# A change to a kernel

A Trainium2 kernel in Tile. Each change is traced through the code before it is run; then its result is given, and at the end why.

## The inputs

From the reference program:

~~~python
D_MODEL = 1024
BATCH = 1
SEQ = 512
DEPTH = 1
HEAD_DIM = 64
NSA_HEADS = 8
NSA_KV_HEADS = 2
SWA_HEADS = 8
SWA_KV_HEADS = 2
N_HEADS = NSA_HEADS + SWA_HEADS
MIX_WIDTH = N_HEADS * HEAD_DIM
CMP_LEN = 32
CMP_STRIDE = 16
CMP_HIDDEN = 128
SEL_LEN = 64
N_SEL = 16
NSA_WINDOW = 512
NSA_Q_BLOCK = 64
SWA_WINDOW = 128
SWA_Q_BLOCK = 128
D_FF = 2816
CONV_W = 3
PLE_DIM = 256
RMS_EPS = 1e-6
NEG_INF = -1e30
FORCE_BONUS = 1e6
NSA_Q_W = NSA_HEADS * HEAD_DIM
NSA_KV_W = NSA_KV_HEADS * HEAD_DIM
NSA_GATE_W = 3 * NSA_HEADS
SWA_Q_W = SWA_HEADS * HEAD_DIM
SWA_KV_W = SWA_KV_HEADS * HEAD_DIM
IN_SPLITS = [NSA_Q_W] + [NSA_KV_W] * 6 + [NSA_GATE_W, SWA_Q_W, SWA_KV_W, SWA_KV_W]
IN_WIDTH = sum(IN_SPLITS)
IN_SPLIT_POINTS = [int(v) for v in np.cumsum(IN_SPLITS)[:-1]]
kernel_name = 'hybrid_nsa_swa_sink_convffn_block'
_drawn_inputs = setup_inputs
def setup_inputs(seed: int = 0) -> dict:
    key = jax.random.key(seed)
    ks = jax.random.split(key, 24)
    f32 = jnp.float32
    L = DEPTH
    def nrm(k, shape, scale):
        return jax.random.normal(k, shape, f32) * scale
    def gain(k):
        return 1.0 + 0.02 * jax.random.normal(k, (L, D_MODEL), f32)
    return {
        'x': nrm(ks[0], (BATCH, SEQ, D_MODEL), 1.0),
        'p': nrm(ks[1], (DEPTH, BATCH, SEQ, PLE_DIM), 1.0),
        'attn_pre_g': gain(ks[2]),
        'w_in': nrm(ks[3], (L, D_MODEL, IN_WIDTH), D_MODEL ** -0.5),
        'cmp_pe_k': nrm(ks[4], (L, CMP_LEN, HEAD_DIM), 0.02),
        'cmp_w1_k': nrm(ks[5], (L, CMP_LEN * HEAD_DIM, CMP_HIDDEN), (CMP_LEN * HEAD_DIM) ** -0.5),
        'cmp_w2_k': nrm(ks[6], (L, CMP_HIDDEN, HEAD_DIM), CMP_HIDDEN ** -0.5),
        'cmp_pe_v': nrm(ks[7], (L, CMP_LEN, HEAD_DIM), 0.02),
        'cmp_w1_v': nrm(ks[8], (L, CMP_LEN * HEAD_DIM, CMP_HIDDEN), (CMP_LEN * HEAD_DIM) ** -0.5),
        'cmp_w2_v': nrm(ks[9], (L, CMP_HIDDEN, HEAD_DIM), CMP_HIDDEN ** -0.5),
        'sinks': nrm(ks[10], (L, SWA_HEADS), 1.0),
        'w_o': nrm(ks[11], (L, MIX_WIDTH, D_MODEL), MIX_WIDTH ** -0.5),
        'attn_post_g': gain(ks[12]),
        'mlp_pre_g': gain(ks[13]),
        'w_gate_up': nrm(ks[14], (L, D_MODEL, 2 * D_FF), D_MODEL ** -0.5),
        'conv_w': nrm(ks[15], (L, CONV_W, D_FF), CONV_W ** -0.5),
        'conv_b': nrm(ks[16], (L, D_FF), 0.01),
        'w_down': nrm(ks[17], (L, D_FF, D_MODEL), D_FF ** -0.5),
        'mlp_post_g': gain(ks[18]),
        'w_ple': nrm(ks[19], (L, PLE_DIM, D_MODEL), PLE_DIM ** -0.5),
        'w_ple_gate': nrm(ks[20], (L, D_MODEL, D_MODEL), D_MODEL ** -0.5),
    }
def setup_inputs(seed=0):
    import zlib
    import numpy as np
    out = dict(_drawn_inputs(seed))
    spreads = {}
    factors = {'cmp_pe_k': 8.0,
     'cmp_pe_v': 6.058,
     'attn_post_g': 3.629,
     'mlp_pre_g': 3.42,
     'conv_b': 23.411,
     'mlp_post_g': 18.652}
    for name, (base, spread) in spreads.items():
        noise = np.random.default_rng([zlib.crc32(name.encode()), seed]).standard_normal(out[name].shape)
        drawn = base * np.exp(spread * noise) if base else spread * noise
        out[name] = __import__('jax').numpy.asarray(drawn.astype(out[name].dtype))
    for name, factor in factors.items():
        out[name] = (out[name] * factor).astype(out[name].dtype)
    return out
~~~

## The kernel

This version passes the check below.

~~~python
from contextlib import contextmanager
import numpy as np
import concourse.bass as bass
import concourse.tile as tile
from concourse import mybir
F32 = mybir.dt.float32
F32R = mybir.dt.float32r
I32 = mybir.dt.int32
AF = mybir.ActivationFunctionType
ALU = mybir.AluOpType
P = 128
T = 512
D = 1024
KC = D // P
NFF = 22
NQT = T // P
HD = 64
NCMP = 32
EPS = 1e-6
BIG = 1e34
SLOPES = [float(np.float32(2.0 ** (-(h + 1) / 2.0))) for h in range(16)]
C_GPRE, C_GPOST, C_GMLP, C_GMPOST = 0, 8, 16, 24
C_CW = 32
C_CB = C_CW + 3 * NFF
C_SINK = C_CB + NFF
C_PEK = C_SINK + 8
C_PEV = C_PEK + 16
NCOL = C_PEV + 16
URGENT = -100000
FILL = 100000
LATE = 200000
SLOTS = {"u": 23, "kn": 4, "p": 6, "pt": 3, "tt": 2}
YTAG = ["u"] * 11 + ["p"] * 6 + ["kn"] * 3 + ["pt"] * 2
TCARGS = dict(schedule_with_timeline_sim=True)
FILL_STEP = 650.0
RATES = [0.5, 0.5, 0.7, 0.7]
class Block:
    def __init__(self, tc, io, ctx):
        self.tc = tc
        self.nc = tc.nc
        self.io = io
        en = ctx.enter_context
        self.cp = en(tc.tile_pool(name="const", bufs=1))
        self.up = en(tc.tile_pool(name="u", bufs=1))
        self.wrp = en(tc.tile_pool(name="wr", bufs=2))
        self.whp = en(tc.tile_pool(name="wh", bufs=3))
        self.rp = en(tc.tile_pool(name="rb", bufs=2))
        self.sp = en(tc.tile_pool(name="s", bufs=4))
        self.tp = en(tc.tile_pool(name="tiny", bufs=2))
        self.pp = en(tc.tile_pool(name="ps", bufs=1, space=bass.MemoryType.PSUM))
        self.n = 0
        self.phase = "x"
        self.mark = {}
        self.fillers = []
        self.credit = 0.0
        self.rate = 1.0
        self.last = None
        self.pinned = None
    @contextmanager
    def prio(self, base):
        tc = self.tc
        keep = tc.cur_priority
        tc.cur_priority = max(base, self.mark.get(base, base))
        yield
        self.mark[base] = tc.cur_priority
        tc.cur_priority = keep
    def nm(self, s):
        self.n += 1
        return f"{self.phase}_{s}_{self.n}"
    def u(self, shape, dtype=F32, tag="u"):
        return self.up.tile(shape, dtype, tag=tag, name=self.nm("u"), bufs=SLOTS[tag])
    def s(self, shape, dtype=F32, tag="s"):
        return self.sp.tile(shape, dtype, tag=tag, name=self.nm("s"), bufs={"s": 4, "as": 2}[tag])
    def tiny(self, shape, tag, dtype=F32, bufs=2):
        return self.tp.tile(shape, dtype, tag=tag, name=self.nm(tag), bufs=bufs)
    def ps(self, tag):
        bufs = {"mm": 2, "s": 3, "t": 2, "o": 1}[tag]
        return self.pp.tile([P, T], F32, tag=tag, name=self.nm("ps" + tag), bufs=bufs)
    ROT = ["mm", "s", "t", "mm", "s", "t", "s", "o"]
    def weight(self, src, n=1024, hi="act", lo="dve"):
        nc = self.nc
        raw = self.wrp.tile([P, n], F32, tag="wr", name=self.nm("wr"))
        nc.sync.dma_start(raw, src)
        wt = self.whp.tile([P, 2, n], F32R, tag="wh", name=self.nm("wh"))
        if hi == "act":
            nc.scalar.activation(wt[:, 0, :], raw, AF.Copy)
        elif hi == "dve":
            nc.vector.tensor_copy(wt[:, 0, :], raw)
        else:
            nc.gpsimd.tensor_scalar(wt[:, 0, :], raw, 1.0, 1.0, op0=ALU.mult, op1=ALU.mult)
        eng = nc.vector if lo == "dve" else nc.gpsimd
        eng.tensor_sub(wt[:, 1, :], raw, wt[:, 0, :].bitcast(F32))
        return wt
    def mm3(self, ps, wt, off, x, start, stop):
        mm = self.nc.tensor.matmul
        hi = wt[:, 0, off : off + P]
        lo = wt[:, 1, off : off + P]
        self.pin(mm(ps, hi, x[:, 0, :], start=start, stop=False))
        mm(ps, hi, x[:, 1, :], start=False, stop=False)
        mm(ps, lo, x[:, 0, :], start=False, stop=stop)
    def pin(self, r):
        if self.pinned is not None:
            self.tc.add_manual_dep(r.ins, self.pinned.name, mybir.DependencyInfo(
                mybir.DependencyClass.NoSync, mybir.DependencyReason.DATA), reason="filler")
    def gemm_steps(self, ps, wt, xs, start=True, stop=True):
        n = len(xs)
        for i, x in enumerate(xs):
            self.mm3(ps, wt, i * P, x, start and i == 0, stop and i == n - 1)
            yield
    def gemm(self, *a, **k):
        for _ in self.gemm_steps(*a, **k):
            pass
    def fill(self, ns):
        self.credit += ns * self.rate
        while self.credit > 0 and self.fillers:
            self.credit -= FILL_STEP
            self.fill_step()
    def fill_step(self):
        phase, self.phase = self.phase, "fill"
        self.pinned = self.last
        try:
            next(self.fillers[0])
        except StopIteration:
            self.fillers.pop(0)
        self.pinned = None
        self.phase = phase
    def drain(self, gen):
        while any(f is gen for f in self.fillers):
            self.fill_step()
    def att(self, r):
        self.last = r.ins
        return r
    def rstd(self, acc, cname):
        with self.prio(URGENT):
            return self.rstd_(acc, cname)
    def rstd_(self, acc, cname):
        nc = self.nc
        ps = self.ps("t")
        for tb in range(NQT):
            nc.tensor.matmul(ps[:, tb : tb + 1], acc[:, tb * P : (tb + 1) * P], self.ones, start=True, stop=True)
        v = self.tiny([P, NQT], "rv")
        nc.vector.tensor_scalar(v, ps[:, 0:NQT], 1.0 / D, EPS, op0=ALU.mult, op1=ALU.add)
        sh = self.tiny([P, NQT], "rsh", I32)
        nc.vector.tensor_scalar(sh, v.bitcast(I32), 1, None, op0=ALU.logical_shift_right)
        y = self.cp.tile([P, NQT], F32, name=cname + "c")
        nc.vector.tensor_scalar(y.bitcast(I32), sh, -1.0, float(0x5F3759DF), op0=ALU.mult, op1=ALU.add)
        t = self.tiny([P, NQT], "rt")
        h = self.tiny([P, NQT], "rh")
        nc.vector.tensor_scalar(h, v, -0.5, None, op0=ALU.mult)
        for _ in range(3):
            nc.vector.tensor_mul(t, y, y)
            nc.vector.tensor_mul(t, t, h)
            nc.vector.scalar_tensor_tensor(y, t, 1.5, y, op0=ALU.add, op1=ALU.mult)
        pb = self.ps("t")
        for tb in range(NQT):
            nc.tensor.transpose(pb[:, tb * P : (tb + 1) * P], y[:, tb : tb + 1].broadcast_to([P, P]), self.ident)
        rb = self.rp.tile([P, T], F32, tag="rb", name=cname + "b")
        nc.vector.tensor_copy(rb, pb)
        return y, rb
    def square_acc(self, acc, src, first):
        nc = self.nc
        if first:
            nc.scalar.activation(acc, src, AF.Square)
        else:
            sq = self.s([P, T])
            nc.scalar.activation(sq, src, AF.Square)
            nc.vector.tensor_add(acc, acc, sq)
    def load_late(self, dst, src):
        self.tc.keep_in_program_order(self.nc.sync.dma_start(dst, src))
    def move(self, dst, src):
        self.nc.sync.dma_start(dst.bitcast(F32), src.bitcast(F32))
    def consts(self):
        nc, cp = self.nc, self.cp
        self.cols = cp.tile([P, NCOL], F32, name="cols")
        nc.scalar.dma_start(self.cols, self.io["cols"])
        self.ones = cp.tile([P, 1], F32, name="ones")
        nc.gpsimd.memset(self.ones, 1.0)
        self.ident = cp.tile([P, P], F32, name="ident")
        nc.gpsimd.memset(self.ident, 1.0)
        nc.gpsimd.affine_select(out=self.ident, in_=self.ident, compare_op=ALU.is_equal, fill=0.0, base=0,
                                pattern=[[-1, P]], channel_multiplier=1)
    def col(self, i):
        return self.cols[:, i : i + 1]
    def bias_tables(self):
        self.phase = "biastables"
        nc = self.nc
        fr = nc.gpsimd.to_reg(BIG)
        it = self.s([P, T], I32)
        nc.gpsimd.iota(it, pattern=[[-1, T]], base=T - P, channel_multiplier=1)
        dist = self.u([P, 7 * P])
        self.dist = dist[:, :T]
        nc.vector.tensor_copy(self.dist, it)
        nc.gpsimd.affine_select(out=self.dist, in_=self.dist, compare_op=ALU.is_ge, fill=fr, base=T - P,
                                pattern=[[-1, T]], channel_multiplier=1)
        self.dist_w = dist[:, T : 6 * P]
        nc.gpsimd.affine_select(out=self.dist_w, in_=self.dist[:, T - 2 * P :], compare_op=ALU.is_ge, fill=fr, base=-1,
                                pattern=[[1, 2 * P]], channel_multiplier=-1)
        ic = self.s([P, NQT, NCMP], I32)
        nc.gpsimd.iota(ic, pattern=[[P, NQT], [-16, NCMP]], base=-31, channel_multiplier=1)
        self.dist_c = dist[:, 6 * P :].rearrange("p (t n) -> p t n", n=NCMP)
        nc.vector.tensor_copy(self.dist_c, ic)
        nc.gpsimd.affine_select(out=self.dist_c, in_=self.dist_c, compare_op=ALU.is_ge, fill=fr, base=-31,
                                pattern=[[P, NQT], [-16, NCMP]], channel_multiplier=1)
        self.rowok = self.cp.tile([P, 1], F32, name="rowok")
        nc.gpsimd.affine_select(out=self.rowok, in_=self.ones, compare_op=ALU.is_ge, fill=0.0, base=-31,
                                pattern=[[0, 1]], channel_multiplier=1)
        self.nsink = self.cp.tile([P, 8], F32, name="nsink")
        nc.vector.tensor_scalar(self.nsink, self.cols[:, C_SINK : C_SINK + 8], -1.0, None, op0=ALU.mult)
        self.qscale = self.cp.tile([P, 8], F32, name="qscale")
        for h in range(16):
            sl = SLOPES[8 + h if h < 8 else h - 8]
            nc.gpsimd.memset(self.qscale[h % 2 * 64 : h % 2 * 64 + 64, h // 2 : h // 2 + 1], -(HD ** -0.5) / sl)
    def load_x(self):
        self.phase = "loadx"
        nc = self.nc
        self.xg = []
        self.wv = []
        acc = self.s([P, T])
        for c in range(KC):
            if c % 2 == 0:
                x2 = self.u([P, 2, T], F32, "p")
            xt = x2[:, c % 2, :]
            nc.sync.dma_start(xt, self.io["xT"][:, c, :])
            self.wv.append(self.weight(self.io["wv"][c], 408))
            g = self.u([P, 2, T], F32R)
            nc.scalar.activation(g[:, 0, :], xt, AF.Copy, scale=self.col(C_GPRE + c))
            nc.vector.scalar_tensor_tensor(g[:, 1, :], xt, self.col(C_GPRE + c), g[:, 0, :].bitcast(F32),
                                           op0=ALU.mult, op1=ALU.subtract)
            self.square_acc(acc, xt, c == 0)
            self.xg.append(g)
        self.xacc = acc
    def v_natural(self):
        self.phase = "vnatural"
        nc = self.nc
        NV = 408
        pv = [self.ps(t) for t in ("s", "s", "s", "o")]
        for c in range(KC):
            x = self.xg[c]
            hi, lo = self.wv[c][:, 0, :], self.wv[c][:, 1, :]
            for tb in range(NQT):
                ts = slice(tb * P, (tb + 1) * P)
                o = pv[tb][:, :NV]
                nc.tensor.matmul(o, x[:, 0, ts], hi, start=c == 0, stop=False)
                nc.tensor.matmul(o, x[:, 0, ts], lo, start=False, stop=False)
                nc.tensor.matmul(o, x[:, 1, ts], hi, start=False, stop=c == KC - 1)
        self.r1c, self.r1b = self.rstd(self.xacc, "r1")
        self.vs = []
        self.gate = self.cp.tile([P, NQT, 24], F32, name="gate")
        for tb in range(NQT):
            v = self.s([P, T])
            nc.scalar.activation(v[:, :NV], pv[tb][:, :NV], AF.Copy, scale=self.r1c[:, tb : tb + 1])
            vt = self.u([P, 6, 2, HD], F32R)
            vv = v[:, : 6 * HD].rearrange("p (k d) -> p k d", k=6)
            nc.vector.tensor_copy(vt[:, :, 0, :], vv)
            nc.vector.tensor_sub(vt[:, :, 1, :], vv, vt[:, :, 0, :].bitcast(F32))
            self.vs.append(vt)
            e = self.tiny([P, 24], "ge")
            nc.scalar.activation(e, v[:, 6 * HD : NV], AF.Exp, scale=-1.0)
            nc.vector.tensor_scalar(e, e, 1.0, None, op0=ALU.add)
            nc.vector.reciprocal(self.gate[:, tb, :], e)
    def proj_weight(self, f, lo="dve"):
        return self.weight(self.io["win"][f], lo=lo)
    def proj(self, wt, f=None):
        nc = self.nc
        ps = self.ps("mm")
        yield from self.gemm_steps(ps, wt, self.xg)
        v = self.s([P, T])
        if f is None:
            nc.vector.tensor_mul(v, ps, self.r1b)
        else:
            nc.vector.scalar_tensor_tensor(v, ps, self.qscale[:, f : f + 1], self.r1b, op0=ALU.mult, op1=ALU.mult)
        t = self.u([P, 2, T], F32R, "tt")
        nc.scalar.activation(t[:, 0, :], v, AF.Copy)
        nc.vector.tensor_sub(t[:, 1, :], v, t[:, 0, :].bitcast(F32))
        return t
    def proj_q(self, wt, f):
        t = yield from self.proj(wt, f)
        q = self.u([P, 2, T], F32R)
        self.move(q[0:64, 0, :], t[0:64, 0, :])
        self.move(q[64:128, 0, :], t[0:64, 1, :])
        self.move(q[0:64, 1, :], t[64:128, 1, :])
        self.move(q[64:128, 1, :], t[64:128, 0, :])
        self.q[f] = q
    def proj_k(self, wt, dst):
        t = yield from self.proj(wt)
        for g in range(2):
            for part in range(2):
                d = dst(g, part)
                for half in range(2):
                    self.move(d[half * 64 : half * 64 + 64, :], t[g * 64 : g * 64 + 64, part, :])
    def compress_in(self, w, c_pe):
        self.phase = "compress"
        self.phase = "compress"
        nc = self.nc
        wt = self.weight(w)
        ps = self.ps("mm")
        self.gemm(ps, wt, self.xg)
        NX = 66
        xf = self.s([P, KC, NX])
        pv = ps.rearrange("p (s c j) -> p s c j", c=KC, j=2)
        rv = self.r1b.rearrange("p (s c j) -> p s c j", c=KC, j=2)
        for g in range(2):
            gs = slice(g * 64, g * 64 + 64)
            for j in range(2):
                o = xf[j * 64 : j * 64 + 64, :, g * 32 : g * 32 + 32].rearrange("p c s -> p s c")
                nc.vector.tensor_mul(o, pv[gs, :, :, j], rv[gs, :, :, j])
        nc.vector.tensor_copy(xf[:, :, 64:66], self.cols[:, c_pe : c_pe + 16].rearrange("p (c j) -> p c j", j=2))
        xs = self.u([P, 2, T], F32R, "pt")
        xs2 = self.u([P, 2, T], F32R, "p")
        hi = xs.rearrange("p a t -> p (a t)")[:, : KC * NX].rearrange("p (c n) -> p c n", n=NX)
        lo = xs2.rearrange("p a t -> p (a t)")[:, : KC * NX].rearrange("p (c n) -> p c n", n=NX)
        nc.scalar.activation(hi, xf, AF.Copy)
        nc.vector.tensor_sub(lo, xf, hi.bitcast(F32))
        return hi, lo
    def compress(self, hi, lo, w1):
        self.phase = "compress"
        nc = self.nc
        NX = 66
        ps2 = self.ps("s")
        o = ps2[:NX, :256]
        for half in range(2):
            w1t = self.weight(w1[half])
            for cc in range(4):
                c = half * 4 + cc
                wh, wl = w1t[:, 0, cc * 256 : cc * 256 + 256], w1t[:, 1, cc * 256 : cc * 256 + 256]
                nc.tensor.matmul(o, hi[:, c, :], wh, start=c == 0, stop=False)
                nc.tensor.matmul(o, hi[:, c, :], wl, start=False, stop=False)
                nc.tensor.matmul(o, lo[:, c, :], wh, start=False, stop=c == KC - 1)
        rs = self.s([P, 256])
        nc.scalar.activation(rs[:NX], o, AF.Copy)
        pt = self.ps("t")
        nc.tensor.transpose(pt[:, 0:NX], rs[:NX, 0:128], self.ident[:NX, :NX])
        nc.tensor.transpose(pt[:, 128 : 128 + NX], rs[:NX, 128:256], self.ident[:NX, :NX])
        ab = self.s([P, 2, NX])
        nc.scalar.activation(ab, pt[:, 0:256].rearrange("p (a n) -> p a n", a=2)[:, :, :NX], AF.Copy)
        b = self.tiny([P, 1], "pb")
        nc.vector.tensor_add(b, ab[:, 0, 64:65], ab[:, 1, 65:66])
        h = self.tiny([P, 2, 31], "hpre", bufs=2)
        nc.vector.scalar_tensor_tensor(
            h, ab[:, 0, 0:64].rearrange("p (g n) -> p g n", g=2)[:, :, 0:31], b,
            ab[:, 1, 0:64].rearrange("p (g n) -> p g n", g=2)[:, :, 1:32], op0=ALU.add, op1=ALU.add)
        return h
    def compress_out(self, hk, hv):
        self.phase = "compressout"
        nc = self.nc
        w2 = self.cp.tile([P, 3 * HD], F32, name="w2")
        nc.sync.dma_start(w2, self.io["w2"])
        gk = self.tiny([P, 2, 31], "gk", bufs=1)
        gv = self.tiny([P, 2, 31], "gv", bufs=1)
        nc.scalar.activation(gk, hk, AF.Gelu_apprx_tanh)
        nc.scalar.activation(gv, hv, AF.Gelu_apprx_tanh)
        pk = self.ps("s")
        o = pk[:, 0:62].rearrange("p (g n) -> p g n", g=2)
        nc.tensor.matmul(o, w2[:, 0:128], gk, start=True, stop=True)
        for g in range(2):
            nc.tensor.matmul(pk[0:31, 128 + 64 * g : 192 + 64 * g], gv[:, g, :], w2[:, 128:192], start=True, stop=True)
        for g in range(2):
            z = [self.kn[g][i][:, 31:32] for i in range(2)]
            for a in z:
                nc.vector.memset(a.bitcast(F32), 0.0)
            hi, lo = self.kn[g][0][:, 0:31], self.kn[g][1][:, 0:31]
            nc.vector.tensor_scalar(hi, o[:, g, :], 1.0, None, op0=ALU.mult)
            nc.vector.tensor_sub(lo, o[:, g, :], hi.bitcast(F32))
        self.vc = self.cp.tile([NCMP, 2, 2, HD], F32R, name="vc")
        nc.vector.memset(self.vc.bitcast(F32), 0.0)
        pv = pk[0:31, 128:256].rearrange("p (g d) -> p g d", g=2)
        nc.vector.tensor_copy(self.vc[0:31, :, 0, :], pv)
        nc.vector.tensor_sub(self.vc[0:31, :, 1, :], pv, self.vc[0:31, :, 0, :].bitcast(F32))
    def transpose_split(self, srcs, rows=P):
        nc = self.nc
        pt = self.ps("t")
        for r, src in enumerate(srcs):
            self.att(nc.tensor.transpose(pt[:rows, r * P : (r + 1) * P], src, self.ident))
        t = self.u([P, 2, T], F32R, "pt")
        nc.scalar.activation(t[:rows, 0, :], pt[:rows], AF.Copy)
        nc.vector.tensor_sub(t[:rows, 1, :], pt[:rows], t[:rows, 0, :].bitcast(F32))
        return t
    def put_out(self, po, mix, qt):
        nc = self.nc
        up = self.s([P, T], F32, "as")
        nc.scalar.activation(up[0:64, :], po[64:128, :], AF.Copy)
        of = self.s([P, 2, P], F32, "as")
        pr = po[0:64, :].rearrange("p (c e q) -> p c e q", c=2, e=2)
        ur = up[0:64, :].rearrange("p (c e q) -> p c e q", c=2, e=2)
        for e in range(2):
            nc.vector.tensor_add(of[e * 64 : e * 64 + 64], pr[:, :, e, :], ur[:, :, e, :])
        ts = slice(qt * P, (qt + 1) * P)
        nc.scalar.activation(mix[0][:, :, ts], of, AF.Copy)
        nc.vector.tensor_sub(mix[1][:, :, ts], of, mix[0][:, :, ts].bitcast(F32))
    def scale_rows(self, ap, col):
        self.nc.gpsimd.tensor_scalar(ap, ap, col, 1.0, op0=ALU.mult, op1=ALU.mult)
    def pv(self, blocks, mix, qt):
        nc = self.nc
        po = self.ps("o")
        n = len(blocks)
        def product(i, t, rows, v):
            self.att(nc.tensor.matmul(po, v, t[:rows, 0, :], start=i == 0, stop=False))
            self.att(nc.tensor.matmul(po, v, t[:rows, 1, :], start=False, stop=i == n - 1))
        late = None
        for i, (srcs, rows, v) in enumerate(blocks):
            t = self.transpose_split(srcs, rows)
            if late is not None:
                product(*late)
            late = (i, t, rows, v)
            yield 602
        product(*late)
        self.put_out(po, mix, qt)
        yield 1000
    def score(self, ps, o, lhs, kh, kl):
        self.att(self.nc.tensor.matmul(o, lhs, kh, start=True, stop=False))
        self.att(self.nc.tensor.matmul(o, lhs, kl, start=False, stop=True))
    def swa_scores(self, u):
        self.phase = "swa"
        nc = self.nc
        g, qt = u["g"], u["qt"]
        kh, kl = self.ks
        n = P if qt == 0 else 2 * P
        k0 = 0 if qt == 0 else (qt - 1) * P
        b0 = P if qt == 0 else 0
        p = self.u([P, 4, 2 * P], F32, "p")
        nm = self.tiny([P, 4], "nm")
        for r in range(4):
            if r % 2 == 0:
                ps = self.ps("s")
            o = ps[:, r % 2 * 256 : r % 2 * 256 + 256]
            self.score(ps, o, self.q[4 + 2 * g + r // 2][:, r % 2, qt * P : (qt + 1) * P],
                       kh[:, g, k0 : k0 + 256], kl[:, g, k0 : k0 + 256])
            nc.vector.tensor_tensor_reduce(p[:, r, :n], o[:, :n], self.dist_w[:, b0:], op0=ALU.add, op1=ALU.min,
                                           scale=SLOPES[4 * g + r], scalar=3e38, accum_out=nm[:, r : r + 1])
            yield 70 + n
        ns = self.nsink[:, 4 * g : 4 * g + 4]
        nm2 = self.tiny([P, 4], "nm2")
        nc.vector.tensor_tensor(nm2, nm, ns, op=ALU.min)
        es = self.tiny([P, 4], "es")
        nc.vector.tensor_sub(es, nm2, ns)
        nc.scalar.activation(es, es, AF.Exp)
        sm = self.tiny([P, 4], "sm")
        for r in range(4):
            nc.scalar.activation(p[:, r, :n], p[:, r, :n], AF.Exp, bias=nm2[:, r : r + 1], scale=-1.0,
                                 accum_out=sm[:, r : r + 1])
        rc = self.tiny([P, 4], "rc")
        nc.vector.tensor_add(rc, sm, es)
        nc.vector.reciprocal(rc, rc)
        for r in range(4):
            self.scale_rows(p[:, r, :n], rc[:, r : r + 1])
        yield 400
        u["blocks"] = [
            ([p[:, r, b * P : (b + 1) * P] for r in range(4)], P,
             self.vs[k0 // P + b][:, 4 + g].rearrange("p a d -> p (a d)"))
            for b in range(n // P)
        ]
    def nsa_scores(self, u):
        self.phase = "nsa"
        nc = self.nc
        g, qt = u["g"], u["qt"]
        kh, kl = self.kn[g]
        n = (qt + 1) * P
        nm = self.tiny([P, 4, 3], "nnm")
        sm = self.tiny([P, 4, 3], "nsm")
        rc = self.tiny([P, 4, 3], "nrc")
        pc = self.tiny([P, 4, NCMP], "pc")
        pr = []
        per = max(1, 1024 // (2 * n))
        def scores(lhs, k0, w):
            ps = self.ps("s")
            self.score(ps, ps[:, :w], lhs, kh[:, k0 : k0 + w], kl[:, k0 : k0 + w])
            return ps
        def soft(dst, src, dist, r, b):
            nc.vector.tensor_tensor_reduce(dst, src, dist, op0=ALU.add, op1=ALU.min, scale=SLOPES[8 + 4 * g + r], scalar=3e38,
                                           accum_out=nm[:, r, b : b + 1])
            nc.scalar.activation(dst, dst, AF.Exp, bias=nm[:, r, b : b + 1], scale=-1.0,
                                 accum_out=sm[:, r, b : b + 1])
        for r in range(4):
            h = 4 * g + r
            lhs = self.q[2 * g + r // 2][:, r % 2, qt * P : (qt + 1) * P]
            if r % per == 0:
                pk = self.u([P, per, 2, n], F32, "p")
            p = pk[:, r % per]
            pr.append(p)
            bias = self.dist[:, T - n :]
            cb = self.dist_c[:, qt, :]
            if n + NCMP <= T:
                ps = scores(lhs, 0, max(256, NCMP + n))
                soft(pc[:, r, :], ps[:, 0:NCMP], cb, r, 0)
                soft(p[:, 0, :n], ps[:, NCMP : NCMP + n], bias, r, 1)
            else:
                ps = scores(lhs, 0, 256)
                soft(pc[:, r, :], ps[:, 0:NCMP], cb, r, 0)
                ps = scores(lhs, NCMP, n)
                soft(p[:, 0, :n], ps[:, :n], bias, r, 1)
            yield 240 + n
            ps = scores(lhs, NCMP + T, max(256, n))
            soft(p[:, 1, :n], ps[:, :n], bias, r, 2)
            nc.vector.reciprocal(rc[:, r], sm[:, r])
            nc.vector.tensor_mul(rc[:, r], rc[:, r], self.gate[:, qt, 3 * h : 3 * h + 3])
            for b in range(2):
                self.scale_rows(p[:, b, :n], rc[:, r, b + 1 : b + 2])
            yield 240 + n
        if qt == 0:
            nc.vector.tensor_scalar(rc[:, :, 0], rc[:, :, 0], self.rowok, None, op0=ALU.mult)
        nc.vector.tensor_mul(pc, pc, rc[:, :, 0:1].broadcast_to([P, 4, NCMP]))
        blocks = [([pr[r][:, b, kb * P : (kb + 1) * P] for r in range(4)], P,
                   self.vs[kb][:, 2 * b + g].rearrange("p a d -> p (a d)")) for b in range(2) for kb in range(qt + 1)]
        blocks.append(([pc[:, r, :] for r in range(4)], NCMP, self.vc[:, g].rearrange("p a d -> p (a d)")))
        u["blocks"] = blocks
    def mix_tiles(self):
        return [self.u([P, 2, T], F32R) for _ in range(2)]
    def together(self, a, b):
        gens = [(x, n) for x, n in (a, b) if x is not None]
        done = [0] * len(gens)
        alive = [True] * len(gens)
        while any(alive):
            k = min((k for k in range(len(gens)) if alive[k]), key=lambda k: (done[k] + 1) / gens[k][1])
            try:
                ns = next(gens[k][0])
                done[k] += 1
                self.fill(ns)
            except StopIteration:
                alive[k] = False
    def attention(self):
        io = self.io
        run = lambda gen: [None for _ in gen]
        self.q = {}
        mix = [None] * 4
        self.load_x()
        self.v_natural()
        ck = self.compress_in(io["win"][11], C_PEK)
        cv = self.compress_in(io["win"][12], C_PEV)
        self.kn = [[self.u([P, NCMP + 2 * T], F32R, "kn") for i in range(2)] for g in range(2)]
        self.bias_tables()
        self.phase = "projk"
        run(self.proj_k(self.proj_weight(9), lambda g, part: self.kn[g][part][:, NCMP : NCMP + T]))
        hk = self.compress(*ck, io["w1k"])
        hv = self.compress(*cv, io["w1v"])
        self.compress_out(hk, hv)
        self.phase = "projk"
        run(self.proj_k(self.proj_weight(10), lambda g, part: self.kn[g][part][:, NCMP + T :]))
        self.phase = "projq"
        for f in range(2):
            run(self.proj_q(self.proj_weight(f), f))
        self.ks = [self.u([P, 2, T], F32R) for _ in range(2)]
        ahead = []
        def weights(fs):
            for f in fs:
                ahead.append(self.proj_weight(f, "pool"))
                yield
        def tile_filler(f):
            def gen():
                while len(ahead) < 2 and next(feed, 0) is None:
                    pass
                wt = ahead.pop(0)
                if f == 8:
                    yield from self.proj_k(wt, lambda g, part: self.ks[part][:, g, :])
                else:
                    yield from self.proj_q(wt, f)
            return gen()
        order = [2, 3, 8, 4, 5, 6, 7]
        feed = weights(order)
        qf = {f: tile_filler(f) for f in order}
        self.fillers = [qf[f] for f in order]
        units = [dict(kind="n", g=g, qt=qt) for g in range(2) for qt in (3, 0, 2, 1)]
        units += [dict(kind="s", g=g, qt=qt) for g in range(2) for qt in (3, 0, 2, 1)]
        before = None
        for i, u in enumerate(units + [None]):
            sc = None
            if u is not None:
                k = u["g"] + (0 if u["kind"] == "n" else 2)
                need = [[], [2, 3], [8, 4, 5], [6, 7]][k]
                for f in need:
                    self.drain(qf[f])
                if mix[k] is None:
                    mix[k] = self.mix_tiles()
                self.rate = RATES[k]
                u["mix"] = mix[k]
                sc = (self.nsa_scores(u), 8) if u["kind"] == "n" else (self.swa_scores(u), 5)
            bp = None
            if before is not None:
                bp = (self.pv(before["blocks"], before["mix"], before["qt"]), len(before["blocks"]) + 1)
            self.together(sc or (None, 1), bp or (None, 1))
            if i == NQT * 2:
                self.mix = []
                for k in range(2):
                    self.mix += [(mix[k][0][:, i, :], mix[k][1][:, i, :]) for i in range(2)]
                self.fillers.append(self.out_proj_first())
            before = u
        while self.fillers:
            self.fill_step()
        for k in range(2, 4):
            self.mix += [(mix[k][0][:, i, :], mix[k][1][:, i, :]) for i in range(2)]
    def mixmm(self, ps, wt, ks):
        mm = self.nc.tensor.matmul
        for n, k in enumerate(ks):
            hi, lo = wt[:, 0, n * P : (n + 1) * P], wt[:, 1, n * P : (n + 1) * P]
            xh, xl = self.mix[k]
            self.pin(mm(ps, hi, xh, start=n == 0, stop=False))
            mm(ps, hi, xl, start=False, stop=False)
            mm(ps, lo, xh, start=False, stop=n == len(ks) - 1)
            yield
    def out_proj_first(self):
        nc, io = self.nc, self.io
        self.mo = [self.u([P, 2, T]) for _ in range(4)]
        w = lambda c: self.weight(io["wo"][c][:, : 4 * P], 4 * P, lo="pool")
        wts = [w(0)]
        for c in range(KC):
            if c + 1 < KC:
                wts.append(w(c + 1))
            ps = self.ps("mm")
            yield from self.mixmm(ps, wts[c], range(4))
            nc.scalar.activation(self.mo[c // 2][:, c % 2, :], ps, AF.Copy)
    def out_proj(self):
        self.phase = "outproj"
        nc, io = self.nc, self.io
        acc = self.s([P, T])
        for c in range(KC):
            wt = self.weight(io["wo"][c][:, 4 * P :], 4 * P)
            ps = self.ps("mm")
            for _ in self.mixmm(ps, wt, range(4, 8)):
                pass
            m = self.mo[c // 2][:, c % 2, :]
            nc.vector.tensor_add(m, m, ps)
            self.square_acc(acc, m, c == 0)
        self.e = self.ple_tiles(0, 4)
        _, r = self.rstd(acc, "r2")
        self.x1 = []
        self.h2 = []
        acc = self.s([P, T])
        for j in range(4):
            x1 = self.u([P, 2, T])
            self.load_late(x1, io["xT"][:, 2 * j : 2 * j + 2, :])
            for i in range(2):
                c = 2 * j + i
                m = self.mo[j][:, i, :]
                nc.vector.scalar_tensor_tensor(m, m, self.col(C_GPOST + c), r, op0=ALU.mult, op1=ALU.mult)
                nc.vector.tensor_add(x1[:, i, :], x1[:, i, :], m)
                h = self.u([P, 2, T], F32R)
                nc.scalar.activation(h[:, 0, :], x1[:, i, :], AF.Copy, scale=self.col(C_GMLP + c))
                nc.vector.scalar_tensor_tensor(h[:, 1, :], x1[:, i, :], self.col(C_GMLP + c), h[:, 0, :].bitcast(F32),
                                               op0=ALU.mult, op1=ALU.subtract)
                self.h2.append(h)
                self.square_acc(acc, x1[:, i, :], c == 0)
            self.x1.append(x1)
        self.acc3 = acc
    def ple_tiles(self, c0, c1):
        self.phase = "pletiles"
        nc, io = self.nc, self.io
        pt = self.u([P, 2, T], F32, "tt")
        self.load_late(pt, io["pT"])
        ph = [self.u([P, 2, T], F32R, t) for t in ("tt", "u")]
        for k in range(2):
            nc.scalar.activation(ph[k][:, 0, :], pt[:, k, :], AF.Copy)
            nc.vector.tensor_sub(ph[k][:, 1, :], pt[:, k, :], ph[k][:, 0, :].bitcast(F32))
        wt = self.weight(io["wple"][c0 // 4])
        e = [self.u([P, 2, T], F32, ("u" if c0 else t)) for t in ("pt", "u")]
        for i in range(4):
            ps = self.ps("mm")
            for k in range(2):
                self.mm3(ps, wt, (i * 2 + k) * P, ph[k], k == 0, k == 1)
            nc.scalar.activation(e[i // 2][:, i % 2, :], ps, AF.Copy)
        return e
    def mlp_tile(self, j, pa, pu):
        nc = self.nc
        a = self.am[j % 2]
        nc.vector.tensor_mul(a[:, 2:], pa, self.r3)
        c0 = self.s([P, T])
        w = lambda k: self.col(C_CW + 3 * j + k)
        nc.scalar.activation(c0, a[:, 2 : T + 2], AF.Identity, bias=self.col(C_CB + j), scale=w(2))
        nc.vector.scalar_tensor_tensor(c0, a[:, 1 : T + 1], w(1), c0, op0=ALU.mult, op1=ALU.add)
        nc.vector.scalar_tensor_tensor(c0, a[:, 0:T], w(0), c0, op0=ALU.mult, op1=ALU.add)
        nc.scalar.activation(c0, c0, AF.Gelu_apprx_tanh)
        nc.gpsimd.tensor_mul(c0, c0, self.r3)
        nc.vector.tensor_mul(c0, pu, c0)
        y = self.u([P, 2, T], F32R, YTAG[j])
        nc.scalar.activation(y[:, 0, :], c0, AF.Copy)
        nc.vector.tensor_sub(y[:, 1, :], c0, y[:, 0, :].bitcast(F32))
        self.y.append(y)
    def mlp_up(self):
        self.phase = "mlpup"
        nc, io = self.nc, self.io
        am = self.u([P, 2, T + 2], F32, "kn")
        self.am = [am[:, i, :] for i in range(2)]
        for a in self.am:
            nc.gpsimd.memset(a[:, 0:2], 0.0)
        self.y = []
        ROT = self.ROT
        NB = 2
        wts = [self.weight(io["gu"][i]) for i in range(NB)]
        pss = [self.ps(ROT[i]) for i in range(NB)]
        for k in range(KC):
            for i in range(NB):
                self.mm3(pss[i], wts[i], k * P, self.h2[k], k == 0, k == KC - 1)
        _, self.r3 = self.rstd(self.acc3, "r3")
        for j in range(NB // 2):
            self.mlp_tile(j, pss[2 * j], pss[2 * j + 1])
        n = NB
        for j in range(NB // 2, NFF):
            pp = []
            for i in range(2):
                wt = self.weight(io["gu"][2 * j + i])
                ps = self.ps(ROT[n % 8])
                n += 1
                self.gemm(ps, wt, self.h2)
                pp.append(ps)
            self.mlp_tile(j, pp[0], pp[1])
    def mlp_down(self):
        self.phase = "mlpdown"
        nc, io = self.nc, self.io
        acc = self.s([P, T])
        yo = [self.u([P, 2, T]) for _ in range(4)]
        for c in range(KC):
            ps = self.ps(self.ROT[c % 8])
            k = 0
            for n in (8, 8, 6):
                wt = self.weight(io["down"][c][:, k * P : (k + n) * P], n * P)
                self.gemm(ps, wt, self.y[k : k + n], k == 0, k + n == NFF)
                k += n
            m = yo[c // 2][:, c % 2, :]
            nc.vector.tensor_copy(m, ps)
            self.square_acc(acc, m, c == 0)
        self.e += self.ple_tiles(4, 8)
        _, r = self.rstd(acc, "r4")
        self.x2 = []
        for c in range(KC):
            m = yo[c // 2][:, c % 2, :]
            x = self.x1[c // 2][:, c % 2, :]
            nc.vector.scalar_tensor_tensor(m, m, self.col(C_GMPOST + c), r, op0=ALU.mult, op1=ALU.mult)
            nc.vector.tensor_add(x, x, m)
            h = self.u([P, 2, T], F32R)
            nc.scalar.activation(h[:, 0, :], x, AF.Copy)
            nc.vector.tensor_sub(h[:, 1, :], x, h[:, 0, :].bitcast(F32))
            self.x2.append(h)
    def ple_gate(self):
        self.phase = "plegate"
        nc, io = self.nc, self.io
        for c in range(KC):
            wt = self.weight(io["wpg"][c])
            ps = self.ps(self.ROT[c % 8])
            self.gemm(ps, wt, self.x2)
            s = self.s([P, T])
            nc.scalar.activation(s, ps, AF.Sigmoid)
            nc.vector.tensor_mul(s, s, self.e[c // 2][:, c % 2, :])
            o = self.s([P, T])
            nc.vector.tensor_add(o, s, self.x1[c // 2][:, c % 2, :])
            nc.sync.dma_start(io["out"][c * P : (c + 1) * P, :], o)
    def run(self):
        self.consts()
        self.attention()
        self.tc.cur_priority = LATE
        self.out_proj()
        self.mlp_up()
        self.mlp_down()
        self.ple_gate()
def build(tc, io):
    from contextlib import ExitStack
    with ExitStack() as ctx:
        Block(tc, io, ctx).run()
def tiles(w):
    k, f = w.shape
    return np.ascontiguousarray(w.reshape(k // P, P, f // P, P).transpose(2, 1, 0, 3).reshape(f // P, P, k))
def layout(a):
    x = a["x"][0]
    w = a["w_in"][0]
    chunked = lambda m: np.ascontiguousarray(m.T.reshape(-1, P, T).transpose(1, 0, 2))
    colmat = lambda v: v.reshape(-1, P).T
    pe = lambda p: p.reshape(2, KC, P).transpose(2, 1, 0).reshape(P, 16)
    cols = np.concatenate([
        colmat(a["attn_pre_g"][0]), colmat(a["attn_post_g"][0]), colmat(a["mlp_pre_g"][0]), colmat(a["mlp_post_g"][0]),
        a["conv_w"][0].reshape(3, NFF, P).transpose(2, 1, 0).reshape(P, 3 * NFF), colmat(a["conv_b"][0]),
        np.broadcast_to(a["sinks"][0], (P, 8)), pe(a["cmp_pe_k"][0]), pe(a["cmp_pe_v"][0]),
    ], axis=1)
    win = tiles(np.concatenate([w[:, 0:512], w[:, 1304:1816], w[:, 1816:1944], w[:, 768:896], w[:, 1024:1152],
                                w[:, 512:640], w[:, 640:768]], axis=1))
    wv = np.concatenate([w[:, 896:1024], w[:, 1152:1280], w[:, 1944:2072], w[:, 1280:1304]], axis=1)
    wv = wv.reshape(KC, P, 408)
    w1 = lambda m: m.reshape(2, 2, 4, P, P).transpose(1, 3, 2, 0, 4).reshape(2, P, 1024)
    gu = tiles(a["w_gate_up"][0])
    gu = np.stack([gu[:NFF], gu[NFF:]], axis=1).reshape(2 * NFF, P, D)
    wple = tiles(a["w_ple"][0]).reshape(2, 4, P, 256).transpose(0, 2, 1, 3).reshape(2, P, 1024)
    k2, v2 = a["cmp_w2_k"][0], a["cmp_w2_v"][0]
    r = {
        "xT": chunked(x), "pT": chunked(a["p"][0, 0]), "cols": cols, "win": win, "wv": wv,
        "w1k": w1(a["cmp_w1_k"][0]), "w1v": w1(a["cmp_w1_v"][0]), "w2": np.concatenate([k2, k2, v2], axis=1),
        "wo": tiles(a["w_o"][0]), "gu": gu, "down": tiles(a["w_down"][0]), "wple": wple, "wpg": tiles(a["w_ple_gate"][0]),
    }
    return {k: np.ascontiguousarray(v) for k, v in r.items()}
def kernel(**inputs):
    import concourse.bacc as _bacc
    from concourse.bass_utils import run_bass_kernel_spmd as _run
    data = layout({k: np.asarray(v) for k, v in inputs.items()})
    nc = _bacc.Bacc("TRN2", target_bir_lowering=False, num_devices=1)
    arrays, io = {}, {}
    for name, a in data.items():
        arrays[f"in_{name}_dram"] = a
        io[name] = nc.dram_tensor(f"in_{name}_dram", a.shape, mybir.dt.from_np(a.dtype), kind="ExternalInput").ap()
    io["out"] = nc.dram_tensor("out_0_dram", (D, T), F32, kind="ExternalOutput").ap()
    with tile.TileContext(nc, **TCARGS) as tc:
        build(tc, io)
    r = _run(nc, [arrays], core_ids=[0])
    return np.ascontiguousarray(r.results[0]["out_0_dram"].T)[None]
~~~

## The check

Each version is built for the chip and then run in the instruction-level simulator with its race detector on. The run must end, and the outputs must be finite and agree with the reference within bounds. A version can fail by a data race, a semaphore race, a deadlock, NaN or inf, wrong values, a read of memory that it has not written, or a refusal by the build. The simulator fills memory that was never written with NaN and refuses most reads of bytes that still belong to an earlier tile. Tile gives a tile its slot at its first write; tiles of one tag take their slots in the order in which the code first writes them, while other ready work may be reordered; a deadlock over slots is found when the kernel is built.

## Change 1, to the kernel above

~~~diff
--- before.py
+++ after.py
@@ -30,7 +30,7 @@
 FILL = 100000
 LATE = 200000
 SLOTS = {"u": 23, "kn": 4, "p": 6, "pt": 3, "tt": 2}
-YTAG = ["u"] * 11 + ["p"] * 6 + ["kn"] * 3 + ["pt"] * 2
+YTAG = ["u"] * 14 + ["p"] * 6 + ["pt"] * 2
 TCARGS = dict(schedule_with_timeline_sim=True)
 FILL_STEP = 650.0
 RATES = [0.5, 0.5, 0.7, 0.7]
@@ -77,24 +77,27 @@
         bufs = {"mm": 2, "s": 3, "t": 2, "o": 1}[tag]
         return self.pp.tile([P, T], F32, tag=tag, name=self.nm("ps" + tag), bufs=bufs)
     ROT = ["mm", "s", "t", "mm", "s", "t", "s", "o"]
-    def weight(self, src, n=1024, hi="act", lo="dve"):
+    def weight(self, src, n=1024, hi="act", lo="dve", tag=None):
         nc = self.nc
         raw = self.wrp.tile([P, n], F32, tag="wr", name=self.nm("wr"))
         nc.sync.dma_start(raw, src)
-        wt = self.whp.tile([P, 2, n], F32R, tag="wh", name=self.nm("wh"))
+        if tag is None:
+            wt = self.whp.tile([P, 2, n], F32R, tag="wh", name=self.nm("wh"))
+            whi, wlo = wt[:, 0, :], wt[:, 1, :]
+        else:
+            whi, wlo = self.u([P, n], F32R, tag), self.u([P, n], F32R, tag)
         if hi == "act":
-            nc.scalar.activation(wt[:, 0, :], raw, AF.Copy)
+            nc.scalar.activation(whi, raw, AF.Copy)
         elif hi == "dve":
-            nc.vector.tensor_copy(wt[:, 0, :], raw)
+            nc.vector.tensor_copy(whi, raw)
         else:
-            nc.gpsimd.tensor_scalar(wt[:, 0, :], raw, 1.0, 1.0, op0=ALU.mult, op1=ALU.mult)
+            nc.gpsimd.tensor_scalar(whi, raw, 1.0, 1.0, op0=ALU.mult, op1=ALU.mult)
         eng = nc.vector if lo == "dve" else nc.gpsimd
-        eng.tensor_sub(wt[:, 1, :], raw, wt[:, 0, :].bitcast(F32))
-        return wt
+        eng.tensor_sub(wlo, raw, whi.bitcast(F32))
+        return whi, wlo
     def mm3(self, ps, wt, off, x, start, stop):
         mm = self.nc.tensor.matmul
-        hi = wt[:, 0, off : off + P]
-        lo = wt[:, 1, off : off + P]
+        hi, lo = wt[0][:, off : off + P], wt[1][:, off : off + P]
         self.pin(mm(ps, hi, x[:, 0, :], start=start, stop=False))
         mm(ps, hi, x[:, 1, :], start=False, stop=False)
         mm(ps, lo, x[:, 0, :], start=False, stop=stop)
@@ -157,14 +160,15 @@
         rb = self.rp.tile([P, T], F32, tag="rb", name=cname + "b")
         nc.vector.tensor_copy(rb, pb)
         return y, rb
-    def square_acc(self, acc, src, first):
-        nc = self.nc
+    def square_acc(self, acc, src, first, eng=None):
+        nc = self.nc
+        eng = eng or nc.vector
         if first:
             nc.scalar.activation(acc, src, AF.Square)
         else:
             sq = self.s([P, T])
             nc.scalar.activation(sq, src, AF.Square)
-            nc.vector.tensor_add(acc, acc, sq)
+            eng.tensor_add(acc, acc, sq)
     def load_late(self, dst, src):
         self.tc.keep_in_program_order(self.nc.sync.dma_start(dst, src))
     def move(self, dst, src):
@@ -236,7 +240,7 @@
         pv = [self.ps(t) for t in ("s", "s", "s", "o")]
         for c in range(KC):
             x = self.xg[c]
-            hi, lo = self.wv[c][:, 0, :], self.wv[c][:, 1, :]
+            hi, lo = self.wv[c]
             for tb in range(NQT):
                 ts = slice(tb * P, (tb + 1) * P)
                 o = pv[tb][:, :NV]
@@ -322,7 +326,7 @@
             w1t = self.weight(w1[half])
             for cc in range(4):
                 c = half * 4 + cc
-                wh, wl = w1t[:, 0, cc * 256 : cc * 256 + 256], w1t[:, 1, cc * 256 : cc * 256 + 256]
+                wh, wl = (part[:, cc * 256 : cc * 256 + 256] for part in w1t)
                 nc.tensor.matmul(o, hi[:, c, :], wh, start=c == 0, stop=False)
                 nc.tensor.matmul(o, hi[:, c, :], wl, start=False, stop=False)
                 nc.tensor.matmul(o, lo[:, c, :], wh, start=False, stop=c == KC - 1)
@@ -590,7 +594,7 @@
     def mixmm(self, ps, wt, ks):
         mm = self.nc.tensor.matmul
         for n, k in enumerate(ks):
-            hi, lo = wt[:, 0, n * P : (n + 1) * P], wt[:, 1, n * P : (n + 1) * P]
+            hi, lo = (part[:, n * P : (n + 1) * P] for part in wt)
             xh, xl = self.mix[k]
             self.pin(mm(ps, hi, xh, start=n == 0, stop=False))
             mm(ps, hi, xl, start=False, stop=False)
@@ -611,6 +615,11 @@
         self.phase = "outproj"
         nc, io = self.nc, self.io
         acc = self.s([P, T])
+        self.x1 = []
+        for j in range(4):
+            x1 = self.u([P, 2, T], F32, "kn")
+            self.load_late(x1, io["xT"][:, 2 * j : 2 * j + 2, :])
+            self.x1.append(x1)
         for c in range(KC):
             wt = self.weight(io["wo"][c][:, 4 * P :], 4 * P)
             ps = self.ps("mm")
@@ -621,12 +630,10 @@
             self.square_acc(acc, m, c == 0)
         self.e = self.ple_tiles(0, 4)
         _, r = self.rstd(acc, "r2")
-        self.x1 = []
         self.h2 = []
         acc = self.s([P, T])
         for j in range(4):
-            x1 = self.u([P, 2, T])
-            self.load_late(x1, io["xT"][:, 2 * j : 2 * j + 2, :])
+            x1 = self.x1[j]
             for i in range(2):
                 c = 2 * j + i
                 m = self.mo[j][:, i, :]
@@ -637,20 +644,19 @@
                 nc.vector.scalar_tensor_tensor(h[:, 1, :], x1[:, i, :], self.col(C_GMLP + c), h[:, 0, :].bitcast(F32),
                                                op0=ALU.mult, op1=ALU.subtract)
                 self.h2.append(h)
-                self.square_acc(acc, x1[:, i, :], c == 0)
-            self.x1.append(x1)
+                self.square_acc(acc, x1[:, i, :], c == 0, nc.gpsimd)
         self.acc3 = acc
     def ple_tiles(self, c0, c1):
         self.phase = "pletiles"
         nc, io = self.nc, self.io
         pt = self.u([P, 2, T], F32, "tt")
         self.load_late(pt, io["pT"])
-        ph = [self.u([P, 2, T], F32R, t) for t in ("tt", "u")]
+        ph = [self.u([P, 2, T], F32R, "u" if c0 else t) for t in ("tt", "u")]
         for k in range(2):
             nc.scalar.activation(ph[k][:, 0, :], pt[:, k, :], AF.Copy)
             nc.vector.tensor_sub(ph[k][:, 1, :], pt[:, k, :], ph[k][:, 0, :].bitcast(F32))
         wt = self.weight(io["wple"][c0 // 4])
-        e = [self.u([P, 2, T], F32, ("u" if c0 else t)) for t in ("pt", "u")]
+        e = [self.u([P, 2, T], F32, ("u" if c0 else t)) for t in ("pt", "tt")]
         for i in range(4):
             ps = self.ps("mm")
             for k in range(2):
@@ -659,13 +665,13 @@
         return e
     def mlp_tile(self, j, pa, pu):
         nc = self.nc
-        a = self.am[j % 2]
-        nc.vector.tensor_mul(a[:, 2:], pa, self.r3)
+        a = self.s([P, T])
+        nc.vector.tensor_mul(a, pa, self.r3)
         c0 = self.s([P, T])
         w = lambda k: self.col(C_CW + 3 * j + k)
-        nc.scalar.activation(c0, a[:, 2 : T + 2], AF.Identity, bias=self.col(C_CB + j), scale=w(2))
-        nc.vector.scalar_tensor_tensor(c0, a[:, 1 : T + 1], w(1), c0, op0=ALU.mult, op1=ALU.add)
-        nc.vector.scalar_tensor_tensor(c0, a[:, 0:T], w(0), c0, op0=ALU.mult, op1=ALU.add)
+        nc.scalar.activation(c0, a, AF.Identity, bias=self.col(C_CB + j), scale=w(2))
+        for k in (1, 2):
+            nc.vector.scalar_tensor_tensor(c0[:, k:], a[:, : T - k], w(2 - k), c0[:, k:], op0=ALU.mult, op1=ALU.add)
         nc.scalar.activation(c0, c0, AF.Gelu_apprx_tanh)
         nc.gpsimd.tensor_mul(c0, c0, self.r3)
         nc.vector.tensor_mul(c0, pu, c0)
@@ -676,14 +682,10 @@
     def mlp_up(self):
         self.phase = "mlpup"
         nc, io = self.nc, self.io
-        am = self.u([P, 2, T + 2], F32, "kn")
-        self.am = [am[:, i, :] for i in range(2)]
-        for a in self.am:
-            nc.gpsimd.memset(a[:, 0:2], 0.0)
         self.y = []
         ROT = self.ROT
-        NB = 2
-        wts = [self.weight(io["gu"][i]) for i in range(NB)]
+        NB = 4
+        wts = [self.weight(io["gu"][i], tag="p" if i < 3 else None) for i in range(NB)]
         pss = [self.ps(ROT[i]) for i in range(NB)]
         for k in range(KC):
             for i in range(NB):
@@ -717,6 +719,7 @@
             nc.vector.tensor_copy(m, ps)
             self.square_acc(acc, m, c == 0)
         self.e += self.ple_tiles(4, 8)
+        self.wg = [self.weight(io["wpg"][c], tag="u" if c < 2 else None) for c in range(4)]
         _, r = self.rstd(acc, "r4")
         self.x2 = []
         for c in range(KC):
@@ -731,10 +734,15 @@
     def ple_gate(self):
         self.phase = "plegate"
         nc, io = self.nc, self.io
+        NB = 4
+        pss = [self.ps(self.ROT[c]) for c in range(KC)]
+        for k in range(KC):
+            for c in range(NB):
+                self.mm3(pss[c], self.wg[c], k * P, self.x2[k], k == 0, k == KC - 1)
         for c in range(KC):
-            wt = self.weight(io["wpg"][c])
-            ps = self.ps(self.ROT[c % 8])
-            self.gemm(ps, wt, self.x2)
+            ps = pss[c]
+            if c >= NB:
+                self.gemm(ps, self.weight(io["wpg"][c]), self.x2)
             s = self.s([P, T])
             nc.scalar.activation(s, ps, AF.Sigmoid)
             nc.vector.tensor_mul(s, s, self.e[c // 2][:, c % 2, :])
~~~

### Trace

1. Hunks in order.
   - `YTAG`: 14 "u", 6 "p", 2 "pt" (was 11 "u", 6 "p", 3 "kn", 2 "pt").
   - `weight`: gains `tag`, returns a pair `whi, wlo`; with a tag it takes two [128,1024] tiles.
   - `mm3`, `v_natural`, `compress`, `mixmm`: read the pair.
   - `square_acc`: optional engine; `out_proj` passes `nc.gpsimd` for the second sum.
   - `out_proj`: four `x1` tiles move from "u" to "kn" and load before the weight loop.
   - `ple_tiles`: `ph[0]` is "u" in the second call; `e[1]` of the first call is "tt".
   - `mlp_tile`: `a` becomes an "s" tile, and the two-column zero pad goes.
   - `mlp_up`: `am` is removed, `NB` is 4, three weights use "p".
   - `mlp_down`: `self.wg` holds four weights, two of them in "u".
   - `ple_gate`: eight PSUM tiles named up front, the first four columns interleaved over k.

2. Does any caller still index the old three-dimensional weight? The consumers are `mm3` (through `gemm_steps`, `ple_tiles`, `mlp_up` and `ple_gate`), `self.wv[c]`, `w1t` and `mixmm`. All four now unpack. `proj`, `compress_in` and `out_proj_first` only hand the object on. `hi, lo = (part[...] for part in wt)` yields exactly two values. In the tagged case `whi` is a tile, and `whi.bitcast(F32)` has the form of `self.vc.bitcast(F32)`. Both halves are written before use, by `activation(whi, raw, AF.Copy)` and `tensor_sub(wlo, ...)`.

3. Space. The new tiles are [128,1024] at 4 bytes, 4096 bytes, equal to the existing [P,2,T] tiles of "u" and "p". `x1` is 4096 bytes in "kn", whose slot is already 1056*4 = 4224. The new `a` is 2048 bytes in "s", whose slot is set by `xf` at 8*66*4 = 2112. No slot count changes, so the total does not grow.

4. "kn", 4 slots. `self.kn` has 4 tiles, last read by `nsa_scores` for g=1. The x1 loads come after all of attention in code, so each waits only on earlier reads. They depend on nothing in `out_proj`. x1[0..3] then hold all four slots until `ple_gate`. Does anything later ask for "kn"? `am` is gone and `YTAG` has no "kn" left, so nothing does.

5. "u", 23 slots. At the start of `out_proj`, mix has 8 and mo 4. `ph[1]` adds 1 and h2 adds 8: 21 even before mix is released. In `mlp_up`, mo is freed once its x1 updates are done; h2 8 + y 14 = 22, which fits under 23. This is the tight count, and it holds because x1 and e of the first call are outside "u". In `mlp_down`, y 14 + yo 4 = 18, and h2 is dead.
   Then `ph` 2, `e` 2 and `wg` 4 would make 26 with all y alive. Does that form a cycle? The y tiles are released by the down matmuls, which need only down weights ("wr", "wh") and PSUM, all earlier in code than wg. Raw tiles of wg may sit in "wr", but every down raw was first written before them. The wait therefore ends. After y: yo 4 + ph 2 + e 2 + wg 4 + x2 8 = 20.

6. "tt", 2 slots. First call: `pt` slot 0, `ph[0]` slot 1, `e[1]` third. `e[1]` is first written at i=2, after both `ph` splits have read `pt`, so slot 0 is free without needing `ph[0]` released. `e[1]` stays to the end. Second call: `pt` takes the slot of `ph[0]`, dead after the first call; both `ph` are now "u". Had `ph[0]` stayed "tt" it would have waited on `pt`, which it reads; `"u" if c0 else t` closes that.

7. "pt", 3 slots: `e[0]` plus two y. It fits. "p", 6 slots: three weights by two tiles = 6, after attention's tiles are dead. y for j=14..19 takes the same six after the k loop of the first four columns. Those matmuls depend on none of these y tiles. It closes.

8. "wr" and "wh" in `mlp_up`: raw 0..3 rotate over 2 slots, each freed by its split into "p" or "wh". Only weight 3 uses "wh". In `mlp_down`, wg[2] and wg[3] take 2 of 3 "wh" slots, since `wple` is finished by its matmuls. Weight 4 takes the third; weight 5 waits for wg[2], read in the interleaved loop before it. No cycle.

9. PSUM in `mlp_up`: ROT[0..3] = mm, s, t, mm. "t" has 2 slots; pss[2] holds one until `mlp_tile(1)`. `rstd` needs "t" twice: `ps` takes the free slot, `v` reads it, then `pb` is first written after y, derived from v, so it reuses that slot. So r3 does not depend on pss[2] being released. The loop then starts at j = 2, n = 4, weights 4 and 5; the last trip j=21 reads 42 and 43, within 44.

10. PSUM in `ple_gate`: eight names give mm 2, s 3, t 2, o 1, precisely the slots. First writes per tag: mm 0,3; s 1,4,6; t 2,5; o 7, in code order. Interleaved groups: does a start clear another's partial sum? The Trainium skill's PSUM page limits the clearing to the bank of the output, and each [P,512] fp32 tile is a whole bank. Start is k==0 on the first product, stop on the last at k=7.

11. Convolution. Old: c0[t] = w2*a[t] + w1*a[t-1] + w0*a[t-2], with zeros before t=0. New: k=1 does c0[:,1:] += w(1)*a[:, :511]; k=2 does c0[:,2:] += w(0)*a[:, :510]. At t=0 only w2 applies; at t=1 w2 and w1. The values are identical. Every column of `a` is written by `tensor_mul(a, pa, self.r3)` and every column of c0 by Identity. Output and in1 are the same slice at the same offset, not a shifted overlap. Offsets of 4 and 8 bytes meet fp32 alignment.

12. "s", 4 slots: a and c0 per j. c0's release needs y, whose slots were closed in steps 5 and 7; a is free after k=2. acc3 goes after `rstd`'s matmuls. No tile waits on a later one.

13. GpSimd addition `eng.tensor_add(acc, acc, sq)`: all operands are SBUF fp32, so the skill's ban on GpSimd in PSUM is not met. Each core reads partitions it wrote itself. The ScalarE write of `sq` is a tracked tile dependency. The neighbouring VectorE work uses other tiles.

14. Values at the end: `self.e` has 4 tiles, e[0] "pt", e[1] "tt", two "u"; x1 is updated in place before x2. All are alive for `e[c // 2]` and `x1[c // 2]`. wg[0..3] are columns 0..3 of `wpg`, and 4..7 load in the loop, so coverage is complete.

15. Weighing. No fault was found. The riskiest new access is the extra "tt" tile `e[1]`, together with 22 of 23 "u" slots in `mlp_up`; the first is closed by `"u" if c0 else t` and by `pt` being dead before i=2, the second by x1 living in "kn". The residual doubt is how the builder schedules the early `load_late` of x1. The forecast is a pass.

Verdict before the run: it passes the check (chance of passing: 88 in 100).

### Result

The version passed the check.

## Why change 1 passed

A near version deadlocked:

~~~text
DeadlockException: Deadlock detected!
Tile pletiles_u_909_5443 (needed by I-5445, InstActivation from kernel.py::656) is waiting for a slot of tag 'tt' of pool 'u' (bufs=2); all of that tag's slots are held by pletiles_u_606_3007, pletiles_u_908_5441.
Tile pletiles_wr_925_5500 (needed by I-5501, InstDMACopy from kernel.py::83) is waiting for a slot of tag 'wr' of pool 'wr' (bufs=2); all of that tag's slots are held by pletiles_wr_919_5488, pletiles_wr_922_5494.
If the tiles on a line above must be live at the same time, raise bufs= for their tag or give some of them another tag.
  line 803, in kernel: with tile.TileContext(nc, **TCARGS) as tc:
~~~

From that version to this one:

~~~diff
--- before.py
+++ after.py
@@ -652,5 +652,5 @@
         pt = self.u([P, 2, T], F32, "tt")
         self.load_late(pt, io["pT"])
-        ph = [self.u([P, 2, T], F32R, t) for t in ("tt", "u")]
+        ph = [self.u([P, 2, T], F32R, "u" if c0 else t) for t in ("tt", "u")]
         for k in range(2):
             nc.scalar.activation(ph[k][:, 0, :], pt[:, k, :], AF.Copy)
~~~

The easiest place to break is tag "tt", with two slots. The first `ple_tiles` call now places `e[1]` there, through `for t in ("pt", "tt")`, and `self.e` keeps it until `ple_gate`. The second call therefore has one "tt" slot left, which `pt` takes.

The near version also asked "tt" for `ph[0]`. Its first writer is `nc.scalar.activation(ph[k][:, 0, :], pt[:, k, :], AF.Copy)`, which reads `pt`. So `pt` could not be released until `ph[0]` had a slot, and `e[1]` could not be released before work later in the code.

The message fits: `pletiles_u_909_5443`, needed by an InstActivation, waits while `pletiles_u_606_3007` (likely the first call's `e[1]`) and `pletiles_u_908_5441` (likely the second `pt`) hold the slots. The "wr" line is likely a consequence. Counting names, its three tiles are the raw weights of `self.wg` 0, 1 and 2. The splits of the first two need "u" tiles queued behind the second call's two `e` tiles, whose products need `ph[0]`.

`"u" if c0 else t` removes the request in the second call. In the first call "tt" carries `pt`, `ph[0]` and `e[1]`, but `e[1]` is first written at i=2, when the splits have already read `pt`. The rule, from the message and Tile's slot behaviour, is that a tile needs a free slot at its first write.

The trace in hindsight. The forecast was right. Step 6 decided it: it named the cycle that the near version met and the expression that removes it. Step 13 is false in "Each core reads partitions it wrote itself": at the first GpSimd addition (c=1), `acc` was written by ScalarE through `nc.scalar.activation(acc, src, AF.Square)`. Only from c=2 on does GpSimd read its own `acc`. The other recounts hold, among them 22 of 23 "u" slots, 26 and 20 later, 6 of 6 in "p" and eight PSUM tiles. The doubt in step 15 about the early `load_late` is settled by the result for this build and simulator run. The chip was not run.

To carry over. When a long-lived tile moves into a small tag, recount every later call that uses that tag, and check whether a new tile's first writer reads a tile already holding one of its slots.
